# A change to a kernel

A Trainium2 kernel in Tile. Each change is traced through the code before it is run; then its result is given, and at the end why.

## The inputs

From the reference program:

~~~python
D_MODEL = 1024
BATCH = 1
SEQ = 512
DEPTH = 2
N_MIXERS = 4
GROUP_WIDTH = D_MODEL // N_MIXERS
HEAD_DIM = 64
FOX_HEADS = GROUP_WIDTH // HEAD_DIM
RET_HEADS = GROUP_WIDTH // HEAD_DIM
POOL_WINDOWS = (2, 4, 8, 16)
POOL_GROUPS = len(POOL_WINDOWS)
POOL_GROUP_DIM = GROUP_WIDTH // POOL_GROUPS
CONV_WIDTH = 31
CONV_CH = GROUP_WIDTH
N_IN = 3 * GROUP_WIDTH + FOX_HEADS + GROUP_WIDTH + 4 * GROUP_WIDTH + 2 * CONV_CH
D_FF = ((8 * D_MODEL + 3 * 256 - 1) // (3 * 256)) * 256
Q_BLOCK = 128
RET_CHUNK = 128
ROPE_BASE = 10000.0
EPS = 1e-6
kernel_name = "hymba_style_fox_pool_retnet_conformer_trunk"
_drawn_inputs = setup_inputs
def setup_inputs(seed: int = 0) -> dict:
    key = jax.random.key(seed)
    ks = jax.random.split(key, 24)
    f32 = jnp.float32
    D, G = D_MODEL, GROUP_WIDTH
    nrm = lambda k, shape, s: jax.random.normal(k, shape, f32) * s
    return {
        "x": jax.random.normal(ks[0], (BATCH, SEQ, D), f32),
        "c": jax.random.normal(ks[1], (BATCH, D), f32),
        "positions": jnp.broadcast_to(jnp.arange(SEQ, dtype=jnp.int32)[None, :], (BATCH, SEQ)),
        "ada_w": nrm(ks[2], (DEPTH, D, 6 * D), 0.5 * D ** -0.5),
        "ada_b": nrm(ks[3], (DEPTH, 6 * D), 0.01),
        "norm_mix_g": 1.0 + nrm(ks[4], (DEPTH, D), 0.1),
        "norm_ffn_g": 1.0 + nrm(ks[5], (DEPTH, D), 0.1),
        "w_in": nrm(ks[6], (DEPTH, D, N_IN), D ** -0.5),
        "fox_fb": jax.random.uniform(ks[7], (DEPTH, FOX_HEADS), f32, 2.0, 5.0),
        "pool_w": nrm(ks[8], (DEPTH, POOL_GROUPS, POOL_GROUP_DIM, POOL_GROUP_DIM), POOL_GROUP_DIM ** -0.5),
        "pool_scale": 1.0 + nrm(ks[9], (DEPTH, G), 0.1),
        "ret_gn_g": 1.0 + nrm(ks[10], (DEPTH, G), 0.1),
        "conv_w": nrm(ks[11], (DEPTH, CONV_WIDTH, CONV_CH), CONV_WIDTH ** -0.5),
        "conv_b": nrm(ks[12], (DEPTH, CONV_CH), 0.01),
        "conv_ln_g": 1.0 + nrm(ks[13], (DEPTH, CONV_CH), 0.1),
        "conv_ln_b": nrm(ks[14], (DEPTH, CONV_CH), 0.01),
        "w_out": nrm(ks[15], (DEPTH, D, D), D ** -0.5),
        "ffn_w1": nrm(ks[16], (DEPTH, D, D_FF), D ** -0.5),
        "ffn_w3": nrm(ks[17], (DEPTH, D, D_FF), D ** -0.5),
        "ffn_w2": nrm(ks[18], (DEPTH, D_FF, D), D_FF ** -0.5),
        "final_g": 1.0 + nrm(ks[19], (D,), 0.1),
    }
def setup_inputs(seed=0):
    import zlib
    import numpy as np
    out = dict(_drawn_inputs(seed))
    spreads = {}
    factors = {'ada_b': 3.514,
     'pool_scale': 2.87,
     'ret_gn_g': 3.87,
     'conv_b': 8.0,
     'conv_ln_g': 3.671,
     'conv_ln_b': 46.052,
     'fox_fb': 24.328}
    for name, (base, spread) in spreads.items():
        noise = np.random.default_rng([zlib.crc32(name.encode()), seed]).standard_normal(out[name].shape)
        drawn = base * np.exp(spread * noise) if base else spread * noise
        out[name] = __import__('jax').numpy.asarray(drawn.astype(out[name].dtype))
    for name, factor in factors.items():
        out[name] = (out[name] * factor).astype(out[name].dtype)
    return out
~~~

## The kernel

This version passes the check below. Parts that the changes do not touch are left out, as marked.

~~~python
import math
from contextlib import ExitStack
import concourse.bass as bass
import concourse.tile as tile
from concourse import mybir
from concourse._compat import with_exitstack
from concourse.masks import make_identity
F32 = mybir.dt.float32
F32R = mybir.dt.float32r
I32 = mybir.dt.int32
AF = mybir.ActivationFunctionType
# ... lines 12 to 17 stand in the diff
D = 1024
KD = D // P
DEPTH = 2
N_IN = 2564
D_FF = 2816
CONV_W = 31
PAD = CONV_W - 1
EPS = 1e-6
BIG = 1e30
COL = dict(fq=0, fk=256, fv=512, pu=772, rq=1028, rk=1284, rv=1540, rg=1796, cu=2052)
# ... lines 28 to 34 stand in the diff
BUFS = dict(pw=2, ada=KN["bada"], ared=2, qk=4, acs=KN["bacs"], v=2, ff1=1, ff2=1, ff3=1, ff4=1, cumD=2, P=KN["bP"], rP=KN["brP"], PT=KN["bPT"], mx=KN["bmx"], cb=1,
            vs=1, t=KN["bt"], pl=KN["bpl"], rx=KN["brx"], hp=2, hc=2, st=2, r8=KN["br8"])
C_U, C_BIG, C_RC, C_DM, C_XI, C_COL, C_PM = 0, 128, 256, 288, 800, 1056, 1068
N_CST = C_PM + (P if KN["RD"] == "pe" else 0)
@with_exitstack
def trunk(ctx, tc, x, c, positions, ada_w, ada_b, norm_mix_g, norm_ffn_g, w_in, fox_fb,
# ... lines 41 to 47 stand in the diff
    ps = ctx.enter_context(tc.tile_pool(name="ps", bufs=1, space=PSUM))
    dr = ctx.enter_context(tc.tile_pool(name="dr", bufs=2, space=bass.MemoryType.DRAM))
    uid = [0]
    def nm(s):
        uid[0] += 1
        return f"{s}_{uid[0]}"
    def const(shape, name, dt=F32):
        return cp.tile(list(shape), dt, tag=name, name=name)
    def tmp(tag, w=None):
        full = dict(pw=P, ared=32, mx=8, vs=16, ff1=16, ff2=16, ff3=16, ff4=16, t=S, pl=TW, hp=PAD + S, v=1040,
                    st=64, r8=16).get(tag, S)
        t_ = tp.tile([P, full], F32, tag=tag, name=nm(tag), bufs=BUFS[tag])
        return t_[:, 0:full if w is None else w]
    def bank():
        return ps.tile([P, S], F32, tag="mm", name=nm("mm"), bufs=KN["MM"])
    def small():
        return ps.tile([P, S], F32, tag="sm", name=nm("sm"), bufs=KN["SM"])
    def banks_of(n):
        return [bank() if i < KN["MM"] else small() for i in range(n)]
# ... lines 67 to 70 left out
    def tri(ap, n):
        return ap.rearrange("p (a n) -> p a n", n=n)
# ... lines 73 to 77 left out
    ident = const([P, P], "ident")
    make_identity(nc, ident)
    ones = const([P, P], "ones")
    G.memset(ones, 1.0)
    sel = const([P, 32], "sel")
    hones = const([P, 2], "hones")
    G.memset(hones, 0.0)
    for hh in range(2):
# ... lines 86 to 99 left out
    yh = [const([P, S], f"yh{k}", F32R) for k in range(KD)]
    yl = [const([P, S], f"yl{k}", F32R) for k in range(KD)]
# ... lines 102 to 104 left out
    cact = const([P, KD], "cact")
# ... lines 106 to 109 left out
    for name, _, n in VB:
        voff[name] = rows
        rows += n
    nvec = rows
    vecT = const([P, nvec], "vecT")
    vecH = const([P, nvec], "vecH")
# ... lines 116 to 120 left out
        raw = wp.tile([P, PIECE], F32, tag="raw", name=nm("raw"), bufs=NR)
        return tri(raw[:, 0:nk * nn], nn)
    def fetch_w(src, nk, nn):
        raw = raw_tile(nk, nn)
# ... lines 125 to 132 left out
        h = wp.tile([P, PIECE], F32R, tag="wh", name=nm("wh"), bufs=NW)
# ... lines 134 to 136 left out
        lo = wp.tile([P, PIECE], F32R, tag="wl", name=nm("wl"), bufs=NW)
        V.tensor_tensor(out=lo[:, 0:n], in0=raw, in1=f(h[:, 0:n]), op=ALU.subtract)
# ... lines 139 to 149 left out
    for l in range(DEPTH):
# ... lines 151 to 160 left out
        outs = 0
# ... lines 162 to 176 left out
    tiles = []
# ... lines 178 to 190 left out
    def start_bg(name, g, front=False):
        running.insert(0 if front else len(running), [name, 0.0, g])
        return g
    def step(e):
        try:
            next(e[2])
        except StopIteration:
            running.remove(e)
    def slot(w=1.0):
        for e in list(running):
            e[1] += RATE[cur["layer"]][e[0]] * w * cur["on"]
            while e[1] >= 1.0 and e in running:
                e[1] -= 1.0
                step(e)
    def finish_bg(gens):
        for g in gens:
            for e in [e for e in running if e[2] is g]:
# ... lines 208 to 216 stand in the diff
        PE.matmul(o, ll, rh, start=False, stop=stop)
    FULL = ((0, S),)
    HALF = ((0, H2), (H2, S))
    def group(n, th, tl, nk, cols, done):
        ws = [take() for _ in range(n)]
        banks = banks4()[:n]
        for (a, b) in cols:
# ... lines 224 to 230 stand in the diff
                done(i, banks[i], a, b)
                if b == S:
                    rel()
                slot(2.0 * (b - a) / S)
    def one(th, tl, nk):
        h, lo = take()
        b = bank()
        for k in range(nk):
            if k == 4:
                slot()
            mm3(b, h[:, k], lo[:, k], th[k], tl[k], k == 0, k == nk - 1)
        rel()
        return b
    def token_major(n, done):
        ws = [take() for _ in range(2)]
        for t in range(4):
            b = bank()
            for kk in range(KD):
# ... lines 249 to 255 left out
    def ada_set(l, j, n, pt):
        V.tensor_tensor(out=mod[l][:, j:j + n], in0=pt, in1=adbT[:, l * 48 + j:l * 48 + j + n], op=ALU.add)
    def ada_add(acc, r, kk):
        ck = cact[:, kk:kk + 1]
        if kk == 0:
            V.tensor_scalar(out=acc, in0=r, scalar1=ck, scalar2=None, op0=ALU.mult)
        else:
            V.scalar_tensor_tensor(out=acc, in0=r, scalar=ck, in1=acc, op0=ALU.mult, op1=ALU.add)
    slotn, accn = [0], [0]
    aux = ps.tile([P, S], F32, tag="aux", name="aux", bufs=1)
    aux_at = [0]
    def aux_cols(n):
        aux_at[0] += n
        return aux[:, aux_at[0] - n:aux_at[0]]
    def first_acc(w):
        ring = ["acs"] * KN["bacs"] + ["P"] * KN["bP"] + ["rP"] * KN["brP"] + ["qk"] * 4
        accn[0] += 1
        return tmp(ring[accn[0] % len(ring)], w)
    def first_load(j, n):
        kk = 4 // n
        rs = []
        for k0 in range(0, KD, kk):
            s_ = slotn[0] % 16
            slotn[0] += 1
            r = tp.tile([P, S], F32, tag=("ah", "al")[s_ % 2] + str(s_ // 2), name=nm("ad"), bufs=1)
            r = tri(r, n * P)
# ... lines 282 to 322 stand in the diff
                PE.matmul(pt[32 * q:32 * q + 32, 0:KD], sel, tri(red, 4)[:, :, q], start=True, stop=True)
            ada_set(l, part * KD, KD, pt[:, 0:KD])
            yield
    def make_gs(l, i, k0=0, n=KD):
        o = (8 if i == 0 else 32) + k0
        g = vaT[:, l * 8 + k0:l * 8 + k0 + n] if i == 0 else vecT[:, voff["nf"] + l * 8 + k0:voff["nf"] + l * 8 + k0 + n]
        V.scalar_tensor_tensor(out=gs[l][i][:, k0:k0 + n], in0=mod[l][:, o:o + n], scalar=1.0, in1=g,
                               op0=ALU.add, op1=ALU.mult)
    def token_sums(src, n):
        pt = aux_cols(n)
        for t in range(n):
            PE.matmul(pt[:, t:t + 1], src[:, t * P:(t + 1) * P], ones[:, 0:1], start=True, stop=True)
        return pt
    def rsqrt(out_, ms):
        G.tensor_tensor(out=out_, in0=ms, in1=mhalf[:, 0:ms.shape[-1]], op=ALU.pow)
    def token_rsqrt(pt, n, scale, eng="V"):
        r = tmp("r8")
        if eng == "A":
            A.activation(r[:, 0:n], pt[:, 0:n], AF.Identity, bias=eps, scale=scale)
        else:
            V.tensor_scalar(out=r[:, 0:n], in0=pt[:, 0:n], scalar1=scale, scalar2=EPS, op0=ALU.mult, op1=ALU.add)
        rsqrt(r[:, 8:8 + n], r[:, 0:n])
        return r[:, 8:8 + n]
    def spread(r, n):
        pb = small()
        for t in range(n):
            PE.matmul(pb[:, t * P:(t + 1) * P], r[:, t:t + 1].to_broadcast([P, P]), ident, start=True, stop=True)
        return pb
    def mod_t(l, i, k, u, v, rs):
        y = tmp("t", v - u)
        V.scalar_tensor_tensor(out=y, in0=xT[:, k, u:v], scalar=gs[l][i][:, k:k + 1], in1=rs,
                               op0=ALU.mult, op1=ALU.mult)
# ... lines 355 to 360 left out
    def mod_lo(l, i, k, u, v, y):
        sh = shift(l, i, k)
        V.scalar_tensor_tensor(out=yl[k][:, u:v], in0=y, scalar=sh, in1=f(yh[k][:, u:v]), op0=ALU.add, op1=ALU.subtract)
    def modulate(l, i, k, u, v, rs):
        y = mod_t(l, i, k, u, v, rs)
        mod_hi(l, i, k, u, v, y)
        mod_lo(l, i, k, u, v, y)
    class Norm:
        def __init__(self, l, i):
            self.l, self.i, self.acc, self.cnt = l, i, {}, {}
        def chunk(self, k, a, b):
            for (u, v) in HALF:
                if u < a or v > b:
                    continue
                n = self.cnt.get(u, 0)
                if n == 0:
                    self.acc[u] = tmp("P", H2)
                    A.activation(self.acc[u], xT[:, k, u:v], AF.Square)
                else:
                    sq = tmp("PT", H2)
                    A.activation(sq, xT[:, k, u:v], AF.Square)
# ... lines 382 to 390 stand in the diff
        return (tp.tile([P, S], F32R, tag=f"ah{k}", name=nm("ah"), bufs=1),
                tp.tile([P, S], F32R, tag=f"al{k}", name=nm("al"), bufs=1))
    def split(pair, src):
        A.copy(pair[0], src)
        V.tensor_tensor(out=pair[1], in0=src, in1=f(pair[0]), op=ALU.subtract)
    xn, ssq = [], const([P, 4], "ssq0")
    def load_x(t):
        xt = wp.tile([P, PIECE], F32, tag="wh", name=nm("xn"), bufs=NW)[:, 0:D]
        nc.sync.dma_start(xt, x[0, t * P:(t + 1) * P, :])
        xn.append(xt)
    def use_x(t):
        for hf in range(2):
            pt = small()
            for j in range(4):
                PE.transpose(pt[:, j * P:(j + 1) * P], xn[t][:, (hf * 4 + j) * P:(hf * 4 + j + 1) * P], ident)
            (V.tensor_copy if hf else A.copy)(xT[:, hf * 4:hf * 4 + 4, t * P:(t + 1) * P], tri(pt, P))
        junk = wp.tile([P, PIECE], F32, tag="wl", name=nm("xq"), bufs=NW)[:, 0:D]
# ... lines 408 to 419 left out
    pt = small()
# ... lines 421 to 430 left out
    pt = small()
# ... lines 432 to 438 left out
    OF = KN["OF"]
# ... lines 440 to 443 left out
    def first_tasks(si, part):
# ... lines 445 to 452 left out
        at = task("l" + c, k0, load)
        def one(k):
            rk, ck, w = st["r"][k], cact[:, k:k + 1], who[k]
# ... lines 456 to 482 left out
        at = task("p" + c, k0, group, 0.0, (at,))
# ... lines 484 to 496 left out
        at = task("lw" + q, k, load)
        at = task("wh" + q, k, hi, 0.0, (at,))
        return st, task("wl" + q, k, lo, 0.0, (at,))
    def chunk_tasks(k):
# ... lines 501 to 504 left out
        at = task("t", k, tt, 0.0, (put_c[k],))
        at = task("yh", k, lambda: mod_hi(0, 0, k, 0, S, st["t"]), 0.0, (at, put_h[k]))
        at = ready[k] = task("yl", k, lambda: mod_lo(0, 0, k, 0, S, st["t"]), 0.0, (at,))
# ... lines 508 to 513 left out
        if k % 4 == 3:
            wq, atw = weight_tasks(k + k // 4 + 1, k, "q")
            def prodq(i, q):
                h, lo = wq["w"]
                if len(fqb) <= i:
                    fqb.append(small())
                kk = k - 3 + q
                mm3(fqb[i], h[:, q, i * P:(i + 1) * P], lo[:, q, i * P:(i + 1) * P], yh[kk], yl[kk], kk == 0, kk == KD - 1)
            for q in range(4):
                for i in range(2):
                    last[4 + i] = task("mq", k, lambda i=i, q=q: prodq(i, q), (q * 2 + i) * OF["dq"],
# ... lines 525 to 527 left out
        put_c += first_tasks(si, 1)
        put_h += first_tasks(si, 0)
    for k in range(KD):
        chunk_tasks(k)
    tasks.sort(key=lambda e: e[:2])
    with (tc.manual_schedule(engines={dict(V=V, A=A, G=G, P=PE, S=nc.sync)[e].engine for e in KN["MS"]})
# ... lines 534 to 539 stand in the diff
    V.tensor_reduce(out=sel, in_=ident.rearrange("p (a n) -> p n a", n=32), axis=AX.X, op=ALU.add)
    def after(t_, k=KN["GK"], at=0):
# ... lines 542 to 571 stand in the diff
        pi = tp.tile([P, S], I32, tag="rx", name=nm("pi"), bufs=BUFS["rx"])
        after(pi.bitcast(F32))
        nc.sync.dma_start(pi, positions.to_broadcast([P, S]))
        ang = tmp("rx")
        kk = cos_t
        V.tensor_copy(ang, pi)
        V.tensor_scalar(out=ang, in0=ang, scalar1=inv_c, scalar2=None, op0=ALU.mult)
        M = 12582912.0
        V.tensor_scalar(out=kk, in0=ang, scalar1=1.0 / (2 * math.pi), scalar2=M, op0=ALU.mult, op1=ALU.add)
        V.tensor_scalar(out=kk, in0=kk, scalar1=-M, scalar2=None, op0=ALU.add)
        yield
        c1 = 6.28125
        c2 = 0.0019350051879882812
        c3 = 2 * math.pi - c1 - c2
        for cc in (c1, c2, c3):
            V.scalar_tensor_tensor(out=ang, in0=kk, scalar=-cc, in1=ang, op0=ALU.mult, op1=ALU.add)
        lim = 3.1415925
        V.tensor_scalar(out=ang, in0=ang, scalar1=lim, scalar2=-lim, op0=ALU.min, op1=ALU.max)
        yield
        A.activation(sin_t, ang, AF.Sin)
        if KN["RD"] != "pe":
            V.tensor_scalar(out=sin_t, in0=sin_t, scalar1=sgn_c, scalar2=None, op0=ALU.mult)
        V.scalar_tensor_tensor(out=ang, in0=ang, scalar=-1.0, in1=ang, op0=ALU.mult, op1=ALU.max)
        A.activation(cos_t, ang, AF.Sin, bias=hpi, scale=-1.0)
        yield
    mix = [None] * 8
    def held(k):
        return tp.tile([P, S], F32, tag=k, name=nm(k), bufs=1)
    def conv_glu(ab, gb):
        hp = tmp("hp", PAD + S)
        G.memset(hp[:, 0:PAD], 0.0)
        sg = tmp("t")
        A.activation(sg, gb, AF.Tanh, scale=0.5)
        V.scalar_tensor_tensor(out=hp[:, PAD:], in0=sg, scalar=1.0, in1=ab, op0=ALU.add, op1=ALU.mult)
        return hp
    def conv_gen(l, hps):
        hcs = [tmp("hc") for _ in range(2)]
        for j in range(2):
            A.activation(hcs[j], hps[j][:, 0:S], AF.Identity, scale=cwT[:, l, j, 0:1], bias=col("cb", l * 2 + j))
        for t in range(1, CONV_W):
            for j in range(2):
                V.scalar_tensor_tensor(out=hcs[j], in0=hps[j][:, t:t + S], scalar=cwT[:, l, j, t:t + 1],
                                       in1=hcs[j], op0=ALU.mult, op1=ALU.add)
            yield
        yield
        pm = small()
        for j in range(2):
            PE.matmul(pm, ones, hcs[j], start=j == 0, stop=j == 1)
        for j in range(2):
            V.scalar_tensor_tensor(out=hcs[j], in0=pm, scalar=-1.0 / 256, in1=hcs[j], op0=ALU.mult, op1=ALU.add)
        sqs = [tmp("t") for _ in range(2)]
        for j in range(2):
# ... lines 624 to 630 stand in the diff
            V.tensor_tensor(out=hcs[j], in0=hcs[j], in1=rs, op=ALU.mult)
            A.activation(hcs[j], hcs[j], AF.Identity, scale=hcol("clg", l * 2 + j), bias=hcol("clb", l * 2 + j))
            A.activation(sqs[j], hcs[j], AF.Tanh)
            V.scalar_tensor_tensor(out=hcs[j], in0=sqs[j], scalar=1.0, in1=hcs[j], op0=ALU.add, op1=ALU.mult)
            mix[6 + j] = act_pair(6 + j)
            split(mix[6 + j], hcs[j])
        yield
    def log_forget(l, ff):
        z = tmp("ff1")
        V.tensor_tensor(out=tri(z, 4), in0=ff, in1=fb[:, l:l + 1, :].to_broadcast([P, 4, 4]), op=ALU.add)
        t1 = tmp("ff2")
        V.scalar_tensor_tensor(out=t1, in0=z, scalar=-1.0, in1=z, op0=ALU.mult, op1=ALU.min)
        A.activation(t1, t1, AF.Exp)
        w = tmp("ff3")
        V.tensor_scalar(out=w, in0=t1, scalar1=1.0, scalar2=None, op0=ALU.add)
        d = tmp("ff4")
        V.scalar_tensor_tensor(out=d, in0=w, scalar=-1.0, in1=t1, op0=ALU.add, op1=ALU.subtract)
        A.activation(w, w, AF.Ln)
        V.tensor_tensor(out=w, in0=d, in1=w, op=ALU.subtract)
        V.scalar_tensor_tensor(out=z, in0=z, scalar=0.0, in1=w, op0=ALU.min, op1=ALU.add)
        return tri(z, 4)
    def fox_gen(l, q, k, v):
# ... lines 653 to 658 stand in the diff
                PE.matmul(pt[0:4, t * P:(t + 1) * P], lf[:, b, :], upper if t == b else ones, start=b + t == 0,
                          stop=b == 3)
        cum = held("al1")
        A.copy(cum[0:4, :], pt[0:4, :])
        cbs = [held("ah0"), held("al0"), held("ah1"), tmp("cb")]
        cd = dr.tile([4, S], F32, tag="cum", name=nm("cumd"))
        A.dma_start(cd, cum[0:4, :])
# ... lines 666 to 672 stand in the diff
            cds[h] = cd
        def scores(pair, i):
            w = (i + 1) * P
            sts = [small(), small()]
            for hh in range(2):
                r0 = 64 * hh
                PE.matmul(sts[hh][:, 0:w], q[pair][r0:r0 + 64, i * P:w], k[pair][r0:r0 + 64, 0:w], start=True, stop=True)
            for hh in range(2):
                h, st = 2 * pair + hh, sts[hh]
                cb, cd = cbs[h], cds[h]
# ... lines 683 to 687 left out
                if i > 0:
                    V.tensor_tensor_reduce(out=pr[:, 0:i * P], in0=st[:, 0:i * P], in1=cb[:, 0:i * P], scale=1.0,
# ... lines 690 to 695 left out
                V.tensor_scalar(out=pr[:, 0:w], in0=pr[:, 0:w], scalar1=mx[:, 5:6], scalar2=None, op0=ALU.mult)
                prob[h, i] = pr
        def turn(pair, i):
            w = (i + 1) * P
            for h in (2 * pair, 2 * pair + 1):
                pr = prob.pop((h, i))
                tt = small()
                for j in range(i + 1):
                    PE.transpose(tt[:, j * P:(j + 1) * P], pr[:, j * P:(j + 1) * P], ident)
                prT[h, i] = tmp("PT")
# ... lines 706 to 724 stand in the diff
            if s_ >= 2:
                weigh(*todo[s_ - 2])
            if s_ < n:
                scores(*todo[s_])
            yield
            if 0 <= s_ - 1 < n:
                turn(*todo[s_ - 1])
            if s_ == 3:
                decay(2)
                decay(3)
            yield
    def rope(l, xs, o, scale):
        sw = tmp("rx")
        if KN["RD"] == "pe":
            pt = small()
            PE.matmul(pt, cs[:, C_PM:C_PM + P], xs, start=True, stop=True)
        else:
            pt = sw
            for a in range(4):
                getattr(nc, KN["RD"]).dma_start(sw[32 * a:32 * a + 32, :], xs[32 * (a ^ 1):32 * (a ^ 1) + 32, :])
        V.tensor_tensor(out=o, in0=xs, in1=cos_t, op=ALU.mult)
        V.tensor_tensor(out=sw, in0=pt, in1=sin_t, op=ALU.mult)
        V.tensor_tensor(out=o, in0=o, in1=sw, op=ALU.add)
# ... lines 748 to 754 stand in the diff
        for n in range(4):
            PE.transpose(kt[:, n * P:(n + 1) * P], k[:, n * P:(n + 1) * P], ident)
        km = tmp("rP")
        for hh in range(2):
            A.activation(tri(km, P)[:, :, hh * 64:(hh + 1) * 64], tri(kt, P)[:, :, hh * 64:(hh + 1) * 64],
                         AF.Identity, scale=ccol(4 + 2 * pair + hh))
        sts = [small(), small()]
        for n in range(4):
            for hh in range(2):
                r0 = 64 * hh
                PE.matmul(sts[hh][:, n * P:(n + 1) * P], k[r0:r0 + 64, n * P:(n + 1) * P],
                          q[r0:r0 + 64, n * P:(n + 1) * P], start=True, stop=True)
        prs = []
        for hh in range(2):
            h = 2 * pair + hh
            pr = tmp("rP")
            V.tensor_tensor(out=tri(pr, P), in0=tri(sts[hh], P),
                            in1=tri(cs[:, C_DM + h * P:C_DM + (h + 1) * P], P).to_broadcast([P, 4, P]), op=ALU.mult)
# ... lines 773 to 784 left out
        for n in range(3):
            s_ = tp.tile([P, 64], F32, tag="st", name=nm("st"), bufs=6)
            if n == 0:
                V.tensor_copy(s_, kv[:, 0:64])
            else:
                V.scalar_tensor_tensor(out=s_, in0=st[-1], scalar=ccol(8 + pair), in1=kv[:, n * 64:(n + 1) * 64],
                                       op0=ALU.mult, op1=ALU.add)
            st.append(s_)
        yield
        po = small()
        for n in range(4):
            for hh in range(2):
                h = 2 * pair + hh
                PE.matmul(po[64 * hh:64 * hh + 64, n * P:(n + 1) * P], v[:, n, h * 64:(h + 1) * 64],
                          prs[hh][:, n * P:(n + 1) * P], start=n == 0, stop=False)
        for n in range(1, 4):
            for hh in range(2):
# ... lines 802 to 814 stand in the diff
        o = outs[pair] = tmp("qk")
        V.scalar_tensor_tensor(out=o, in0=po, scalar=hcol("gng", l * 2 + pair), in1=sg[pair], op0=ALU.mult, op1=ALU.mult)
        pb = small()
        for t in range(4):
            for hh in range(2):
                PE.matmul(pb[64 * hh:64 * hh + 64, t * P:(t + 1) * P],
                          r[:, 2 * t + hh:2 * t + hh + 1].to_broadcast([P, 64]), ident, start=True, stop=True)
        V.tensor_tensor(out=o, in0=o, in1=pb, op=ALU.mult)
        mix[4 + pair] = act_pair(4 + pair)
        split(mix[4 + pair], o)
        yield
    LP = 16
    def pool_mix(l, j, u):
        pw = tmp("pw")
        if l == 0:
            after(pw)
        G.memset(pw, 0.0)
        for i in range(2):
            nc.sync.dma_start(pw[i * 64:(i + 1) * 64, i * 64:(i + 1) * 64], pool_w[l, 2 * j + i])
        bufs_ = [tmp("pl"), tmp("pl")]
        def shifted(cur, n, d, lo):
            G.memset(n[:, 0:LP], 0.0)
            if lo:
                A.copy(n[0:lo, LP:], cur[0:lo, LP:])
# ... lines 839 to 842 left out
            cur, free = shifted(cur, free, d, lo), cur
        dl = free[:, 0:S]
        V.tensor_tensor(out=dl[:, 0:16], in0=cur[:, LP:LP + 16], in1=cs[:, C_RC + 16 * j:C_RC + 16 * (j + 1)],
                        op=ALU.mult)
        V.tensor_tensor(out=dl[:, 0:16], in0=dl[:, 0:16], in1=u[:, LP:LP + 16], op=ALU.subtract)
# ... lines 848 to 853 stand in the diff
        A.activation(o, pm, AF.Identity, scale=col("psc", l * 2 + j))
        mix[2 + j] = act_pair(2 + j)
        split(mix[2 + j], o)
        yield
    class Final:
        def __init__(self):
            self.fg = [tmp("rP"), tmp("rP")]
            for i in range(2):
                nc.sync.dma_start(self.fg[i], final_g[i * S:(i + 1) * S].rearrange("(o d) -> o d", o=1).to_broadcast([P, S]))
# ... lines 863 to 876 left out
        def first(self, t):
# ... lines 878 to 880 left out
            sq = tmp("t")
# ... lines 882 to 884 left out
        def second(self, t):
            xo, st = self.xo[t], self.st[t]
            pt = self.trans(t, 1)
            sq = tmp("t")
# ... lines 889 to 893 left out
            V.scalar_tensor_tensor(out=x2, in0=pt, scalar=st[:, 4:5], in1=self.fg[1], op0=ALU.mult, op1=ALU.mult)
# ... lines 895 to 897 left out
    def res_add(l, gcol, n, b, u, v, nrm):
        V.scalar_tensor_tensor(out=xT[:, n, u:v], in0=b[:, u:v], scalar=mod[l][:, gcol + n:gcol + n + 1],
                               in1=xT[:, n, u:v], op0=ALU.mult, op1=ALU.add)
        if nrm is not None:
            nrm.chunk(n, u, v)
    def put(lst):
        def g(i, b, u, v):
            if v == S:
                lst.append(b)
        return g
    for l in range(DEPTH):
        cur["layer"] = l
# ... lines 910 to 921 stand in the diff
        for j in range(2):
# ... lines 923 to 928 stand in the diff
            A.copy(tri(fv, 260)[:, t, :], b[:, 0:260])
        token_major(260, fv_out)
        fg = start_bg("fox", fox_gen(l, fq, fk, fv), KL("FRONT", l))
        for _ in range(KL("FB", l)):
            step([e for e in running if e[0] == "fox"][0])
        slot()
        pg, sg, rq, rk, vbox, ro = [], [], [], [], [], {}
        rgens = [start_bg("ret", ret_gen(l, pair, rq, rk, vbox, ro, sg)) for pair in range(2)]
        def do_pu():
            for j in range(2):
                ub = one(yh, yl, KD)
                finish_bg(pg)
                u = tmp("pl")
                A.copy(u[:, LP:LP + S], ub)
                G.memset(u[:, 0:LP], 0.0)
                pg[:] = [start_bg("pool", pool_mix(l, j, u))]
                slot()
        def do_r(lst, sc):
            finish_bg(early[0:1])
            for j in range(2):
                b = one(yh, yl, KD)
                xs = tmp("rx")
                A.copy(xs, b)
                o = tmp("qk")
                rope(l, xs, o, cs[:, C_XI + j * P:C_XI + (j + 1) * P] if sc else None)
                lst.append(o)
                slot()
        def do_rv():
            rv = tmp("v", 1024)
            sums = tmp("vs")
            def rv_out(t, b):
                V.tensor_reduce(out=sums[:, 4 * t:4 * t + 4], in_=tri(b[:, 0:256], 64), axis=AX.X, op=ALU.add)
                V.scalar_tensor_tensor(out=tri(tri(rv, 256)[:, t, :], 64),
                                       in0=sums[:, 4 * t:4 * t + 4].rearrange("p (h o) -> p h o", o=1).to_broadcast([P, 4, 64]),
                                       scalar=-1.0 / 64, in1=tri(b[:, 0:256], 64), op0=ALU.mult, op1=ALU.add)
            token_major(256, rv_out)
            vbox.append(rv)
            slot()
# ... lines 967 to 973 stand in the diff
                slot()
        def prod_out(b, h, lo, c, q, k, u, v, start, stop):
            c0 = (c % 2) * P
            mm3(b[:, u:v], h[:, q, c0:c0 + P], lo[:, q, c0:c0 + P], mix[k][0][:, u:v], mix[k][1][:, u:v], start, stop)
        def do_o():
            if not outs:
                finish_bg(pg)
                finish_bg([cg])
                if l == 0:
                    while gate1[0] < 1:
                        step([e for e in running if e[0] == "ada"][0])
            i = len(outs)
            outs.append(i)
            h, lo = take()
            qs = KL("OA", l)
# ... lines 989 to 996 left out
        outs = []
# ... lines 998 to 1000 left out
        N1 = KL("N1", l)
        NH = KL("NH", l)
        N1 = min(N1, 8 - NH)
# ... lines 1004 to 1020 left out
        finish_bg(early)
        for i in range(N1):
# ... lines 1023 to 1025 left out
        cur["on"] = KL("OUTP", l)
        if l == 0:
            make_gs(0, 1)
        for i in range(N1, 8 - NH):
# ... lines 1030 to 1032 left out
            if i % 2:
                rel()
            res_add(l, 16, i, b, 0, S, norm2)
            slot()
        banks = banks_of(NH)
        for u, v in HALF:
# ... lines 1039 to 1045 stand in the diff
                    rel()
                res_add(l, 16, i, b, u, v, norm2)
                slot(0.5)
        start_bg("adaV", ada_gen(l, (5,)))
        last_l = l == DEPTH - 1
        nrm = Final() if last_l else Norm(l + 1, 0)
        f0 = 0
        for si, nseg in enumerate(SEGS):
            acts = []
            def glu(b1, b3, idx):
                t_ = tmp("t")
                A.activation(t_, b1, AF.Silu)
                V.tensor_tensor(out=t_, in0=t_, in1=b3, op=ALU.mult)
                pr = act_pair(idx)
                split(pr, t_)
                acts.append(pr)
# ... lines 1062 to 1075 left out
            if si == 0:
                finish_bg([e[2] for e in running])
                if l == 0:
                    start_bg("adaV", ada_gen(1, (0, 1, 2, 3, 4)))
            last = si == len(SEGS) - 1
            ah = [p_[0] for p_ in acts]
            al = [p_[1] for p_ in acts]
# ... lines 1083 to 1088 left out
                    make_gs(1, 0)
                    make_gs(1, 1)
                cur["on"] = 0.0
                group(4, ah, al, nseg, HALF, lambda i, b, u, v: res_add(l, 40, 4 + i, b, u, v, nrm))
            else:
                for i in range(4, 8):
# ... lines 1095 to 1101 stand in the diff
def _constants():
    import numpy as np
    p = np.arange(P)
    cst = np.zeros((P, N_CST), np.float32)
    cst[:, C_U:C_U + P] = p[None, :] >= p[:, None]
    cst[:, C_BIG:C_BIG + P] = np.where(p[None, :] <= p[:, None], 0.0, BIG)
    if KN["RD"] == "pe":
        cst[:, C_PM:C_PM + P] = (p[:, None] == (p[None, :] ^ 32)) * np.where(p[None, :] % 64 < 32, -1.0, 1.0)
    half = (p % 32).astype(np.float32)
    cst[:, C_COL] = np.power(np.float32(10000.0), -half / np.float32(32.0))
# ... lines 1112 to 1122 left out
    for j in range(2):
        lh = np.where(p < 64, lg[2 * j], lg[2 * j + 1])
# ... lines 1125 to 1127 left out
def kernel(**inputs):
# ... lines 1129 to 1133 left out
    for name, a in [(n, inputs[n]) for n in _INS] + [("cst", _constants())]:
        a = _np.ascontiguousarray(a)
        arrays[f"in_{name}"] = a
        args.append(nc.dram_tensor(f"in_{name}", a.shape, mybir.dt.from_np(a.dtype), kind="ExternalInput").ap())
    args.append(nc.dram_tensor("out_0", (1, S, D), F32, kind="ExternalOutput").ap())
# ... lines 1139 to 1142 left out
~~~

## The check

Each version is built for the chip and then run in the instruction-level simulator with its race detector on. The run must end, and the outputs must be finite and agree with the reference within bounds. A version can fail by a data race, a semaphore race, a deadlock, NaN or inf, wrong values, a read of memory that it has not written, or a refusal by the build. The simulator fills memory that was never written with NaN and refuses most reads of bytes that still belong to an earlier tile. Tile gives a tile its slot at its first write; tiles of one tag take their slots in the order in which the code first writes them, while other ready work may be reordered; a deadlock over slots is found when the kernel is built. The race detector takes semaphore waits and drains, with what follows from them, as order. Queue order serves between TensorE's matmuls and transposes, except in the row-tile case below; on another engine it does not order a compute instruction's write after an earlier compute instruction's read, whatever the distance. It also counts as data races, when nothing orders them, two engines on one PSUM bank and 32-partition quadrant, reads included; two matmuls from different row tiles of one tiling mode into one bank and quadrant; and two Pool instructions in which different Q7 cores both read or both write the same 16 partitions, the cores being counted from each operand's start partition. A wait on an engine's compute instruction covers its earlier compute instructions. Most reads of SBUF or PSUM bytes last written under another tensor's name are refused, padding included.

## Change 1, to the kernel above

~~~diff
--- before.py
+++ after.py
@@ -12,6 +12,7 @@
 ALU = mybir.AluOpType
 AX = mybir.AxisListType
 PSUM = bass.MemoryType.PSUM
+SYNC = mybir.DependencyInfo(mybir.DependencyClass.Sync, mybir.DependencyReason.DATA)
 P = 128
 S = 512
 H2 = S // 2
@@ -28,7 +29,7 @@
 SEGS = (8, 7, 7)
 PIECE = 1040
 TW = 528
-KN = {'GA': 3, 'GA1': 3, 'TR': 'V', 'NH': 5, 'NH1': 5, 'ST': ((0, 1), (1, 1), (2, 2), (4, 1), (5, 1), (6, 1), (7, 1)), 'MO': 'pu rk rq rg rv o o o o', 'MO1': 'pu rk rv rq o o o rg o', 'GK': 4, 'RD': 'sync', 'MM': 3, 'SM': 4, 'FB': 1, 'FB1': 2, 'OUTP': 0.0, 'FRONT': 1, 'FRONT1': 0, 'r_rot': 2, 'r_ada': 0.6, 'r_conv': 0.7, 'r_fox': 0.85, 'r_ret': 1, 'r_pool': 0.3, 'r_adaV': 0.4, 'q_conv': 1, 'q_fox': 1.2, 'q_ret': 2, 'q_pool': 0.4, 'q_adaV': 1, 'bP': 4, 'bPT': 2, 'bt': 3, 'brx': 2, 'bmx': 6, 'br8': 4, 'bpl': 3, 'brP': 3, 'bada': 3, 'bacs': 3, 'NR': 2, 'NW': 4, 'N1': 3, 'N11': 1, 'YLG': 9, 'SC': ('AVPPPGPA', 'GGPAVVPP', 'VVVVVVPP', 'VVVVVGVP', 'AAVPAVVP', 'VVVVVVVP', 'VVVVVVVP', 'AAVPAVVP'), 'SH': ('AVAPPPPP', 'VPPPPPAP', 'AAGAAAPP', 'AAAAAAPP', 'AAAAAAGP', 'AVVGAAVG', 'AAAAAAPP', 'AAAAAAPP'), 'MS': '', 'OF': {'lc': -1.907, 'lwq': -2.817, 'lw': -2.364, 'lh': -2.036, 'sc': -1.65, 'ds': 0.034, 'sh': -2.846, 'pc': -0.763, 'mc': -2.466, 'ph': -0.991, 'mh': 0.907, 't': 0.871, 'yh': -1.858, 'yl': 0.927, 'wh': -0.208, 'wl': -2.386, 'whq': -1.469, 'wlq': -0.219, 'mm': 0.333, 'mq': -0.566, 'dq': 0.84}, 'KB': (-4.084, -0.552, 1.672, 3.163, 4.202, 4.915, 6.134, 7.492), 'OA': (1, 0, 2, 3), 'OA1': (0, 1, 3, 2), 'OB': (1, 2, 0, 3), 'OB1': (1, 3, 0, 2), 'OUTP1': 3.0}
+KN = {'GA': 3, 'GA1': 3, 'TR': 'V', 'NH': 5, 'NH1': 5, 'ST': ((0, 1), (1, 1), (2, 2), (4, 1), (5, 1), (6, 1), (7, 1)), 'MO': 'rk rq rv pu rg o o o o', 'MO1': 'rk rq rv pu rg o o o o', 'GK': 4, 'RD': 'sync', 'MM': 3, 'SM': 4, 'FB': 1, 'FB1': 1, 'OUTP': 0.0, 'FRONT': 1, 'FRONT1': 0, 'r_rot': 2, 'r_ada': 0.9, 'r_conv': 1.3, 'r_fox': 1, 'r_ret': 1, 'r_pool': 1, 'r_adaV': 0.4, 'q_conv': 1.3, 'q_fox': 1, 'q_ret': 1, 'q_pool': 1, 'q_adaV': 1, 'bP': 4, 'bPT': 2, 'bt': 3, 'brx': 2, 'bmx': 6, 'br8': 4, 'bpl': 3, 'brP': 4, 'bada': 3, 'bacs': 2, 'NR': 2, 'NW': 4, 'N1': 3, 'N11': 1, 'YLG': 9, 'SC': ('AVPPPGPA', 'GGPAVVPP', 'VVVVVVPP', 'VVVVVGVP', 'AAVPAVVP', 'VVVVVVVP', 'VVVVVVVP', 'AAVPAVVP'), 'SH': ('AVAPPPPP', 'VPPPPPAP', 'AAGAAAPP', 'AAAAAAPP', 'AAAAAAGP', 'AVVGAAVG', 'AAAAAAPP', 'AAAAAAPP'), 'MS': '', 'OF': {'lc': -1.907, 'lwq': -2.817, 'lw': -2.364, 'lh': -2.036, 'sc': -1.65, 'ds': 0.034, 'sh': -2.846, 'pc': -0.763, 'mc': -2.466, 'ph': -0.991, 'mh': 0.907, 't': 0.871, 'yh': -1.858, 'yl': 0.927, 'wh': -0.208, 'wl': -2.386, 'whq': -1.469, 'wlq': -0.219, 'mm': 0.333, 'mq': -0.566, 'dq': 0.84}, 'KB': (-4.084, -0.552, 1.672, 3.163, 4.202, 4.915, 6.134, 7.492), 'OA': (1, 0, 2, 3), 'OA1': (0, 1, 3, 2), 'OB': (1, 2, 0, 3), 'OB1': (1, 3, 0, 2), 'OUTP1': 3.0}
 NW, NR = KN["NW"], KN["NR"]
 KL = lambda n, l: KN[n + "1"] if l else KN[n]
 RATE = tuple({k[2:]: v for k, v in KN.items() if k.startswith(p)} for p in ("r_", "q_"))
@@ -41,7 +42,17 @@
           pool_w, pool_scale, ret_gn_g, conv_w, conv_b, conv_ln_g, conv_ln_b, w_out,
           ffn_w1, ffn_w3, ffn_w2, final_g, cst, out):
     nc = tc.nc
-    V, A, G, PE = nc.vector, nc.scalar, nc.gpsimd, nc.tensor
+    V, A, G = nc.vector, nc.scalar, nc.gpsimd
+    fixed = [False]
+    class PE:
+        @staticmethod
+        def matmul(*a, **kw):
+            m = nc.tensor.matmul(*a, **kw)
+            return tc.keep_in_program_order(m) if fixed[0] else m
+        @staticmethod
+        def transpose(*a, **kw):
+            m = nc.tensor.transpose(*a, **kw)
+            return tc.keep_in_program_order(m) if fixed[0] else m
     cp = ctx.enter_context(tc.tile_pool(name="cp", bufs=1))
     wp = ctx.enter_context(tc.tile_pool(name="wp", bufs=4))
     tp = ctx.enter_context(tc.tile_pool(name="tp", bufs=2))
@@ -208,9 +219,12 @@
                 while e in running:
                     step(e)
     pending = []
-    def flush():
-        while pending:
-            pending.pop(0)()
+    def flush(n=1):
+        for e in list(pending):
+            e[0] -= n
+            if e[0] <= 0:
+                pending.remove(e)
+                e[1]()
     def mm3(o, lh, ll, rh, rl, start, stop):
         PE.matmul(o, lh, rh, start=start, stop=False)
         PE.matmul(o, lh, rl, start=False, stop=False)
@@ -224,7 +238,7 @@
             for i in range(n):
                 h, lo = ws[i]
                 for k in range(nk):
-                    if k == 4:
+                    if k % 2:
                         flush()
                     mm3(banks[i][:, a:b], h[:, k], lo[:, k], th[k][:, a:b], tl[k][:, a:b],
                         k == 0, k == nk - 1)
@@ -282,41 +296,56 @@
             nc.sync.dma_start(r, ada_w[0, k0 * P:(k0 + kk) * P, j * P:(j + n) * P].rearrange("(k p) n -> p k n", p=P))
             rs += [r[:, k] for k in range(kk)]
         return rs
-    def ada_load(l, j, k):
-        r = tmp("ada")
+    def ada_load(l, j, k, nk, n):
+        r = tp.tile([P, 2 * S], F32, tag="ada", name=nm("ada"), bufs=BUFS["ada"])
         if l == 0 and j < 5 * KD:
             after(r)
         elif j >= 5 * KD and KL("GA", l) >= 0:
             after(r, KL("GA", l), S - 1)
-        nc.sync.dma_start(r, ada_w[l, k * P:(k + 1) * P, j * P:(j + 4) * P])
-        return r
+        t_ = tri(r, n * P)
+        nc.sync.dma_start(t_, ada_w[l, k * P:(k + nk) * P, j * P:(j + n) * P].rearrange("(k p) n -> p k n", p=P))
+        return t_
     gate1 = [0]
-    def ada_gen(l, parts, on_pe=False):
+    def ada_pe_gen(l, parts):
+        js = [part * KD + jj for part in parts for jj in range(KD)]
+        ld = [ada_load(l, js[0], 0, KD, 1), ada_load(l, js[1], 0, KD, 1)]
+        acc = None
+        for n in range(len(js) + 1):
+            yield
+            if acc is not None:
+                pt = aux_cols(1)
+                PE.matmul(pt, acc[:, 0:P], sel[:, 0:1], start=True, stop=True)
+                ada_set(l, js[n - 1], 1, pt)
+                gate1[0] += n == KD and l == 0
+            if n == len(js):
+                break
+            r = ld.pop(0)
+            pt = small()
+            for half in range(2):
+                for q in range(4):
+                    k = 4 * half + q
+                    PE.matmul(pt[32 * q:32 * q + 32, 0:P], cact[:, k:k + 1].to_broadcast([P, 32]), r[:, k],
+                              start=half == 0, stop=half == 1)
+            acc = tmp("pw")
+            A.copy(acc, pt[:, 0:P])
+            if n + 2 < len(js):
+                ld.append(ada_load(l, js[n + 2], 0, KD, 1))
+    def ada_gen(l, parts):
         for part in parts:
-            gate1[0] += part == 3 and l == 0
-            red = None if on_pe else tmp("ared")
+            red = tmp("ared")
             for jj in range(0, KD, 4):
                 j = part * KD + jj
                 acc = tmp("acs")
-                for k in range(KD):
-                    ada_add(acc, ada_load(l, j, k), k)
-                    if k % 2 and k < KD - 1:
+                for k in range(0, KD, 2):
+                    r = ada_load(l, j, k, 2, 4)
+                    for q in range(2):
+                        ada_add(acc, r[:, q], k + q)
+                    if k < KD - 2:
                         yield
-                if on_pe:
-                    yield
-                    yield
-                    pt = aux_cols(4)
-                    for i in range(4):
-                        PE.matmul(pt[:, i:i + 1], acc[:, i * P:(i + 1) * P], ones[:, 0:1], start=True, stop=True)
-                    ada_set(l, j, 4, pt)
-                    yield
-                    continue
                 at = tmp("acs")
                 V.transpose(at, acc)
                 V.tensor_reduce(out=red[:, jj * 4:jj * 4 + 16], in_=tri(at, 32), axis=AX.X, op=ALU.add)
                 yield
-            if on_pe:
-                continue
             yield
             pt = small()
             for q in range(4):
@@ -382,9 +411,12 @@
                     V.tensor_tensor(out=self.acc[u], in0=self.acc[u], in1=sq, op=ALU.add)
                 self.cnt[u] = n + 1
                 if n + 1 == KD:
-                    pending.append(lambda u=u, v=v: self.finish(u, v))
-        def finish(self, u, v):
-            rs = spread(token_rsqrt(token_sums(self.acc[u], 2), 2, 1.0 / D, KN["TR"]), 2)[:, 0:H2]
+                    pending.append([3, lambda u=u, v=v: self.sums(u, v)])
+        def sums(self, u, v):
+            r = token_rsqrt(token_sums(self.acc[u], 2), 2, 1.0 / D, KN["TR"])
+            pending.append([4, lambda: self.finish(u, v, r)])
+        def finish(self, u, v, r):
+            rs = spread(r, 2)[:, 0:H2]
             for k in range(KD):
                 modulate(self.l, self.i, k, u, v, rs)
     def act_pair(k):
@@ -534,6 +566,7 @@
           if KN["MS"] else ExitStack()):
         for _, _, fn in tasks:
             fn()
+    fixed[0] = True
     tiles.extend([None] * 10)
     place["take"] = 10
     rel(10)
@@ -542,30 +575,35 @@
         G.tensor_copy(t_[:, 0:1], f(yl[k][:, at:at + 1]))
     after(cs)
     nc.sync.dma_start(cs, cst)
-    vec = tmp("t", P)
+    vec = tmp("rx", P)
     after(vec)
     for name, src, n in VB:
         nc.sync.dma_start(vec[voff[name]:voff[name] + n, :], src.rearrange("l (k p) -> (l k) p", p=P))
-    pt = small()
-    PE.transpose(pt[:, 0:nvec], vec[0:nvec, :], ident[0:nvec, 0:nvec])
-    V.tensor_copy(vecT, pt[:, 0:nvec])
-    V.tensor_scalar(out=vecH, in0=vecT, scalar1=0.5, scalar2=None, op0=ALU.mult)
     cwT = const([P, DEPTH, 2, 32], "cwT")
+    cws = []
     for l in range(DEPTH):
-        cw = tmp("t", 256)
+        cw = tmp("hc", 256)
         after(cw)
         nc.sync.dma_start(cw[0:CONV_W, :], conv_w[l])
-        pt = small()
-        for j in range(2):
-            PE.transpose(pt[:, j * 32:j * 32 + CONV_W], cw[0:CONV_W, j * P:(j + 1) * P], ident[0:CONV_W, 0:CONV_W])
-        for j in range(2):
-            V.tensor_scalar(out=cwT[:, l, j, 0:CONV_W], in0=pt[:, j * 32:j * 32 + CONV_W], scalar1=0.5, scalar2=None,
-                            op0=ALU.mult)
+        cws.append(cw)
     fb = const([P, DEPTH, 4], "fb")
     after(fb[:, 0, :])
     after(fb[:, 1, :])
     for l in range(DEPTH):
         nc.sync.dma_start(fb[:, l, :], fox_fb[l:l + 1, :].to_broadcast([P, 4]))
+    def params():
+        pt = small()
+        PE.transpose(pt[:, 0:nvec], vec[0:nvec, :], ident[0:nvec, 0:nvec])
+        V.tensor_copy(vecT, pt[:, 0:nvec])
+        V.tensor_scalar(out=vecH, in0=vecT, scalar1=0.5, scalar2=None, op0=ALU.mult)
+        for l in range(DEPTH):
+            pt = small()
+            for j in range(2):
+                PE.transpose(pt[:, j * 32:j * 32 + CONV_W], cws[l][0:CONV_W, j * P:(j + 1) * P],
+                             ident[0:CONV_W, 0:CONV_W])
+            for j in range(2):
+                V.tensor_scalar(out=cwT[:, l, j, 0:CONV_W], in0=pt[:, j * 32:j * 32 + CONV_W], scalar1=0.5,
+                                scalar2=None, op0=ALU.mult)
     cos_t = const([P, S], "cos_t")
     sin_t = const([P, S], "sin_t")
     def rotary_gen():
@@ -624,7 +662,9 @@
             A.activation(sqs[j], hcs[j], AF.Square)
         yield
         V.tensor_tensor(out=sqs[0], in0=sqs[0], in1=sqs[1], op=ALU.add)
+        yield
         rs = token_rsqrt(token_sums(sqs[0], 4), 4, 1.0 / 256)
+        yield
         yield
         rs = spread(rs, 4)
         for j in range(2):
@@ -653,6 +693,7 @@
         v = tri(v, 260)
         lf = log_forget(l, v[:, :, 256:260])
         yield
+        yield
         pt = small()
         for b in range(4):
             for t in range(b, 4):
@@ -666,7 +707,7 @@
         for h in range(4):
             nc.sync.dma_start(cbs[h], cd[h:h + 1, :].to_broadcast([P, S]))
         yield
-        cds, prob, prT, outp = {}, {}, {}, {}
+        cds, prob, prT = {}, {}, {}
         def decay(h):
             cd = tmp("cumD")
             V.tensor_tensor(out=tri(cd, P), in0=tri(cbs[h], P), in1=tri(bigm, P).to_broadcast([P, 4, P]), op=ALU.add)
@@ -706,19 +747,19 @@
                 A.copy(prT[h, i][:, 0:w], tt[:, 0:w])
         def weigh(pair, i):
             if i == 0:
-                outp[pair] = small()
+                mix[pair] = act_pair(pair)
+            po = small()[:, 0:P]
             pts = [prT.pop((2 * pair + hh, i)) for hh in range(2)]
             for j in range(i + 1):
                 for hh in range(2):
                     h = 2 * pair + hh
-                    PE.matmul(outp[pair][64 * hh:64 * hh + 64, i * P:(i + 1) * P], v[:, j, h * 64:(h + 1) * 64],
+                    PE.matmul(po[64 * hh:64 * hh + 64, :], v[:, j, h * 64:(h + 1) * 64],
                               pts[hh][:, j * P:(j + 1) * P], start=j == 0, stop=j == i)
-            if i == 3:
-                mix[pair] = act_pair(pair)
-                split(mix[pair], outp[pair])
+            split([p_[:, i * P:(i + 1) * P] for p_ in mix[pair]], po)
         todo = [(p_, i) for p_ in range(2) for i in range(4)]
         decay(0)
         decay(1)
+        yield
         yield
         n = len(todo)
         for s_ in range(n + 2):
@@ -748,7 +789,9 @@
         if scale is not None:
             V.tensor_tensor(out=tri(o, P), in0=tri(o, P), in1=tri(scale, P).to_broadcast([P, 4, P]), op=ALU.mult)
     def ret_gen(l, pair, q, k, vbox, outs, sg):
-        while (pair == 1 and 0 not in outs) or len(k) <= pair or len(q) <= pair:
+        while (pair == 1 and "po" not in outs) or len(k) <= pair or len(q) <= pair:
+            yield
+        for _ in range(3 - 2 * pair):
             yield
         q, k = q[pair], k[pair]
         kt = small()
@@ -802,13 +845,15 @@
                 r0 = 64 * hh
                 PE.matmul(po[r0:r0 + 64, n * P:(n + 1) * P], st[n - 1][r0:r0 + 64, :],
                           q[r0:r0 + 64, n * P:(n + 1) * P], start=False, stop=n == 3)
-        sq = tmp("t")
+        outs["po"] = True
+        sq = tmp("rP")
         A.activation(sq, po, AF.Square)
         yield
         pt = aux_cols(8)
         for t in range(4):
             PE.matmul(pt[:, 2 * t:2 * t + 2], sq[:, t * P:(t + 1) * P], hones, start=True, stop=True)
         r = token_rsqrt(pt, 8, 1.0 / 64)
+        yield
         yield
         while len(sg) <= pair:
             yield
@@ -848,6 +893,8 @@
         V.scalar_tensor_tensor(out=dl[:, 16:], in0=cur[:, LP + 16:], scalar=ccol(2 + j), in1=u[:, LP + 16:LP + S],
                                op0=ALU.mult, op1=ALU.subtract)
         yield
+        if j:
+            yield
         pm = small()
         PE.matmul(pm, pw, dl, start=True, stop=True)
         o = cur[:, 0:S]
@@ -910,12 +957,13 @@
         cur["on"] = 0.0
         early = []
         if l == 0:
-            early = [start_bg("rot", rotary_gen()), start_bg("ada", ada_gen(0, (2, 3, 4), True))]
+            early = [start_bg("rot", rotary_gen()), start_bg("ada", ada_pe_gen(0, (2, 3, 4)))]
         else:
             cub = []
             group(4, yh, yl, KD, HALF, put(cub))
         hps = [conv_glu(cub[2 * j], cub[2 * j + 1]) for j in range(2)]
-        cg = start_bg("conv", conv_gen(l, hps))
+        if l:
+            cg = start_bg("conv", conv_gen(l, hps))
         cur["on"] = 1.0
         fq = [held("ah4"), held("al4")]
         fk = [held("ah5"), held("al5")]
@@ -923,6 +971,9 @@
             A.activation(fq[j], fqb[j] if l == 0 else one(yh, yl, KD), AF.Copy, scale=-0.125)
         for j in range(2):
             A.copy(fk[j], one(yh, yl, KD))
+            if l == 0 and j == 0:
+                params()
+                cg = start_bg("conv", conv_gen(l, hps))
             slot()
         fv = tmp("v")
         def fv_out(t, b):
@@ -967,7 +1018,7 @@
         def do_rg():
             for j in range(2):
                 gb = one(yh, yl, KD)
-                s_ = tmp("hp", S)
+                s_ = tmp("pl", S)
                 A.activation(s_, gb, AF.Tanh, scale=0.5)
                 V.scalar_tensor_tensor(out=s_, in0=s_, scalar=1.0, in1=gb, op0=ALU.add, op1=ALU.mult)
                 sg.append(s_)
@@ -1039,7 +1090,7 @@
             for i in range(8 - NH, 8):
                 b = banks[i - 8 + NH]
                 for q in range(4):
-                    if q == 2:
+                    if q % 2:
                         flush()
                     prod_out(b, *tile_of(i), i, q, (0, 1, 4, 5)[q], u, v, q == 0, q == 3)
                 if v == S and i % 2:
@@ -1095,7 +1146,8 @@
                     res_add(l, 40, i, one(ah, al, nseg), 0, S, None)
                     slot()
             f0 += nseg
-    flush()
+    flush(99)
+    flush(99)
 _INS = ["x", "c", "positions", "ada_w", "ada_b", "norm_mix_g", "norm_ffn_g", "w_in", "fox_fb", "pool_w",
         "pool_scale", "ret_gn_g", "conv_w", "conv_b", "conv_ln_g", "conv_ln_b", "w_out", "ffn_w1", "ffn_w3",
         "ffn_w2", "final_g"]
~~~

### Trace

1. The diff, hunk by hunk.
- KN: new task order `MO`, new rates, `brP` 3→4, `bacs` 3→2.
- PE becomes a wrapper; after the first phase every matmul and transpose gets `keep_in_program_order`.
- `flush` counts down; `group` and the output loop flush at odd k or q.
- `ada_load` tiles become [P, 1024]. `ada_pe_gen` uses `small()`, tag `pw` and one aux column.
- Norm's finish is split into `sums` and `finish`.
- `vec` moves to tag `rx`, `cw` to `hc`; `params()` runs later.
- conv and fox gain yields.
- `weigh` takes a `small()` per block and writes `mix[pair]` from i = 0.
- ret: `sq` moves to `rP`, and pair 1 starts on `"po"`.
- pool gains a yield; `do_rg` moves from `hp` to `pl`; conv starts after `params()`; the tail flushes twice.

2. `ada_pe_gen`: is the sum right? `pt[32q:32q+32, 0:P]` gets k = q with start and k = 4+q with stop. Each q owns one quadrant, so one start does not clear another's bits; the Trainium skill's PSUM page gives the zero region as bank × written quadrants. `sel[:,0]` is 1 at partitions 0, 32, 64 and 96, so `acc.T @ sel[:,0:1]` adds the four partials. 24 aux columns are used, as in the six old groups of 4. `sel` is written before by `V.tensor_reduce`. Tag `pw` has 2 slots: one ada accumulator, read before the next is written, and one pool weight. These lines agree.

3. Do the delayed flushes write `yh` before it is read? A norm half needs 3 + 4 = 7 flushes.
- Layer 0's last group, nk = 7: 3 flushes per i. Half 0 is queued at i = 3; in half 1, sums runs at i = 0, k = 5 and finish at i = 2, k = 1.
- Half 1 is queued last; in layer 1's cub group (4 flushes per i) sums runs at i = 0, k = 5 and finish at i = 1, k = 5, before the (H2, S) pass.
- Output loop: 2 flushes per i over 5 i, finish at i = 6, q = 1.
- The first FFN group is left out; with two or more banks on HALF columns it would give 8 or more flushes, enough.

The tail's two `flush(99)` would run sums, then finish, if any were pending.

4. Moved parameter tiles. `vec` and `pi` fill both `rx` slots, so `ang` waits for the transpose in `params()`. No PE work before that needs `ang`: rope comes in `do_r`. The `hc` tiles are read in `params()` and conv starts after it, so `vecT` and `cwT` are written before use. `after` and the DMAs write what the transposes read.

5. `do_rg` in `pl` (3 slots): pool j = 1 holds u and two buffers. u's last reader, the `dl[:, 16:]` subtract, precedes the yield, so the first `s_` can take that slot; pool's remaining steps run in rg0's slots and free the others before the second. `rP` with 4 slots holds km, two prs and sq. Both pass.

6. Space: `ada` grows by 6144 bytes, `acs` loses 2048, `rP` gains 2048. Several constants are in lines left out, so no total can be formed.

7. `weigh`: which slot does the new `mix[pair]` take? `act_pair(0)` is tags `ah0`, `al0`, each bufs=1. But `cbs = [held("ah0"), held("al0"), held("ah1"), tmp("cb")]`, and `cum` is `al1`. `scores` reads `cb = cbs[h]` in `in1=cb[:, 0:i * P]` up to i = 3. So the split in weigh(0,0), at s_ = 2, cannot write `ah0` until scores(0,3), at s_ = 3, has read it. For pair 1, `ah1` is held by `cbs[2]` until scores(1,3): weigh(1,0) is at s_ = 6, scores(1,3) at s_ = 7. The old code made `mix` at i = 3, after all scores of the pair.

8. Is that alone a cycle? The `po` of weigh keeps its `small()` until split. At s_ = 3, two such po (blocks 0 and 1) are held and scores(0,3) wants two: 4 = `SM`. Other smalls are consumed without needing those splits. It just fits for pair 0, provided no further small is held. At s_ = 7 two po plus two score tiles again make four, though `ah1`, as `cbs[2]`, waits only for the first score tile's read.

9. Who else holds a small then? ret's `po` lives from its matmuls until `V.scalar_tensor_tensor(... in1=sg[pair])`, which needs `do_rg`'s product, and PE is in program order. Pair 1 now starts once `outs["po"]` is set, so two such po may be held.

Count by slots, rates 1, layer 0. Fox step 1 comes from FB, step 2 from the slot after starting. rk gives steps 3–6, rq 7–10. Fox's yields: two after log_forget, one after the DMAs, two after decay, so step 6 is s_ = 0 and s_ begins at step 6 + 2s_: s_ = 2 at 10, 3 at 12, 6 at 18, 7 at 20. ret 0 enters at step 8, yields thrice, and does its scores at step 11.

10. The slots inside `token_major` are in lines left out; call their count x. `do_rv` adds one, at step 11 + x, when `vbox` is filled. pu takes the next 4 slots, rg the 4 after.
- x = 4, one per token block: `vbox` at 15, pu 16–19, rg0's inner slot is 20. If kv follows `vbox` at once, ret 0's po comes at 16 and ret 1's at 19. At step 20 po0, po1 and two fox po are held, and scores(1,3) asks for more, while rg0 is not finished on PE.
- x = 2: rg1's inner slot is 20; po1 is held, with two fox po: the first score tile gets the fourth bank and its vector read frees `ah1`, so it fits.
- x = 0: rg1 ends at 19, both ret po can drain, and it fits.

11. Correction to step 8: room for pair 0 holds in all cases, since ret's po needs `vbox` and so comes after step 12 or in it, behind fox at the front.

12. The cycle, where it occurs: scores(1,3) matmul waits for a small; the fox po waits for split; split waits for `ah1`; `ah1` waits for scores(1,3)'s vector read; ret's po waits for `sg`, whose matmuls stand behind scores(1,3) on PE. No engine reordering breaks this, because PE order is fixed.

13. Weighing. Arithmetic, flush timing and moved parameters hold. The early `act_pair` on tags still held by `cbs`, with PE pinned and four small banks, leaves no bank for scores(1,3) if both ret `po` are held, as with x = 4. The pacing elsewhere (two slots per `one`) makes slots there likely. The forecast is a slot deadlock at build; the doubt is the unseen slot count.

Verdict before the run: it deadlocks (chance of passing: 27 in 100).

### Result

The version deadlocked.

~~~text
DeadlockException: Deadlock detected!
Tile ah_381_2082 (needed by I-2087, InstTensorCopy from kernel.py::426) is waiting for a slot of tag 'ah1' of pool 'tp' (bufs=1); all of that tag's slots are held by ah1_206_1199.
Tile wh_431_2316 (needed by I-2317, InstTensorCopy from kernel.py::145) is waiting for a slot of tag 'wh' of pool 'wp' (bufs=4); all of that tag's slots are held by wh_320_1796, wh_323_1802, wh_360_1992, wh_401_2162.
Tile raw_470_2513 (needed by I-2514, InstDMACopy from kernel.py::139) is waiting for a slot of tag 'raw' of pool 'wp' (bufs=2); all of that tag's slots are held by raw_430_2313, raw_455_2435.
Tile sm_421_2260 (needed by I-2262, InstMatmult from kernel.py::50) is waiting for a slot of tag 'sm' of pool 'ps' (bufs=4); all of that tag's slots are held by sm_357_1960, sm_383_2084, sm_414_2204, sm_420_2253.
If the tiles on a line above must be live at the same time, raise bufs= for their tag or give some of them another tag.
  line 1191, in kernel: with tile.TileContext(nc, schedule_with_timeline_sim=True) as tc:
~~~

## Trying a fix

Steps 7 to 12 found this fault. `ah_381` is pair 1's `mix`, waiting for `ah1`, which `ah1_206` holds as `cbs[2]`. The four `sm` slots are then full, and `sm_421` likely is the second tile of scores(1,3), whose vector read must come before `ah1` is freed.

~~~diff
--- before.py
+++ after.py
@@ -702,5 +702,5 @@
         cum = held("al1")
         A.copy(cum[0:4, :], pt[0:4, :])
-        cbs = [held("ah0"), held("al0"), held("ah1"), tmp("cb")]
+        cbs = [held("ah6"), held("al6"), held("ah7"), tmp("cb")]
         cd = dr.tile([4, S], F32, tag="cum", name=nm("cumd"))
         A.dma_start(cd, cum[0:4, :])
~~~

Fox's splits no longer wait for a later score, so each fox `po` drains at once and two `ret` accumulators leave two small banks. Conv's splits now wait for the scores, but hold no bank; their products come after `rg`, behind scores(1,3) at step 20 if `token_major` has at least one slot. No space is added. The left-out slots and a hidden race or slot wait elsewhere in the large change are the remaining risks. Chance of passing: 66 in 100.

The patched version passed the check.

The run bears out the forecast: with `cbs` off `ah0`, `al0` and `ah1`, fox's `po` drains, which cures the fault without undoing any of the change; the patched version was not run on a chip. It gives up letting conv's splits precede the last scores that read `ah6`, `al6` and `ah7`. "`sm_421` likely is the second tile of scores(1,3)" is false: 2260 and 2261 are its two tiles, so it is the first. That conv's products come late enough rested on left-out slots of `token_major`.

## Why change 1 failed

The deciding rule is that a tag with bufs=1 has one slot, which a new tile gets only after the last reader of the old one. It comes from `act_pair`, `held` and the message. Before the change, `mix[pair]` was made at `i == 3`, after all scores of its pair, so the shared tags did no harm. By their numbers, `sm_383_2084` and `sm_420_2253` are the fox `po` of weigh(1,0) and weigh(1,1). The other two banks, `sm_357` and `sm_414`, are likely ret's two `po`, waiting for `sg`; the message does not say which code made them.

On a chip. The build stops while the instructions are being ordered, so no program exists and nothing reaches a chip.

The trace in hindsight. The verdict was right. Step 7 decided it: weigh(1,0) at s_ = 6 needs `ah1`, and scores(1,3) at s_ = 7 still reads it. Steps 9, 10 and 12 added the full `SM` of 4.

Step 10 rested on the unseen count x and on left-out lines of ret and `token_major`. The held banks fit its x = 4 case, likely with both ret `po` held, but the message does not give x. Step 3's FFN group and step 6's total also rested on left-out lines. The patched version passed, so neither made the check fail there, but the pass confirms no number.

To carry over. When a change makes a tile of a one-slot tag earlier, list the tag's present holder and its last reader; if that reader comes later and needs a PSUM slot kept by the new tile's source, count every bank held at that point.
